# A change to a kernel

A Trainium2 kernel in Tile for eight cores. Each change is traced through the code before it is run; then its result is given, and at the end why.

## The inputs

From the reference program:

~~~python
D_MODEL = 1024
BATCH = 1
SEQ = 1024
DEPTH = 1
N_META = 16
Q_BLOCK = 128
N_DIFF_HEADS = 4
DIFF_QK_DIM = 64
DIFF_V_DIM = 2 * DIFF_QK_DIM
DIFF_WIDTH = N_DIFF_HEADS * DIFF_V_DIM
N_SB_HEADS = 8
SB_HEAD_DIM = 64
SB_WIDTH = N_SB_HEADS * SB_HEAD_DIM
MIX_WIDTH = DIFF_WIDTH + SB_WIDTH
PROJ_SIZES = (
    N_DIFF_HEADS * 2 * DIFF_QK_DIM,
    N_DIFF_HEADS * 2 * DIFF_QK_DIM,
    N_DIFF_HEADS * DIFF_V_DIM,
    N_SB_HEADS * SB_HEAD_DIM,
    N_SB_HEADS * SB_HEAD_DIM,
    N_SB_HEADS * SB_HEAD_DIM,
)
PROJ_WIDTH = sum(PROJ_SIZES)
D_FF = 2816
CONV_WIDTH = 3
EPS = 1e-6
kernel_name = "hymba_diffattn_stickbreaking_convffn"
_drawn_inputs = setup_float32
def setup_float32(seed: int = 0) -> dict:
    key = jax.random.key(0)
    ks = jax.random.split(key, 16)
    f32 = jnp.float32
    nrm = lambda k, shape, s: jax.random.normal(k, shape, f32) * s
    return {
        "x": nrm(ks[0], (BATCH, SEQ, D_MODEL), 1.0),
        "meta_tokens": nrm(ks[1], (N_META, D_MODEL), 1.0),
        "g_attn": 1.0 + nrm(ks[2], (DEPTH, D_MODEL), 0.02),
        "w_in": nrm(ks[3], (DEPTH, D_MODEL, PROJ_WIDTH), D_MODEL ** -0.5),
        "lam_q1": nrm(ks[4], (DEPTH, DIFF_QK_DIM), 0.1),
        "lam_k1": nrm(ks[5], (DEPTH, DIFF_QK_DIM), 0.1),
        "lam_q2": nrm(ks[6], (DEPTH, DIFF_QK_DIM), 0.1),
        "lam_k2": nrm(ks[7], (DEPTH, DIFF_QK_DIM), 0.1),
        "g_diff": 1.0 + nrm(ks[8], (DEPTH, DIFF_V_DIM), 0.02),
        "g_sb": 1.0 + nrm(ks[9], (DEPTH, SB_HEAD_DIM), 0.02),
        "w_out": nrm(ks[10], (DEPTH, MIX_WIDTH, D_MODEL), MIX_WIDTH ** -0.5),
        "g_ffn": 1.0 + nrm(ks[11], (DEPTH, D_MODEL), 0.02),
        "w_up": nrm(ks[12], (DEPTH, D_MODEL, 2 * D_FF), D_MODEL ** -0.5),
        "conv_w": nrm(ks[13], (DEPTH, CONV_WIDTH, 2 * D_FF), CONV_WIDTH ** -0.5),
        "conv_b": nrm(ks[14], (DEPTH, 2 * D_FF), 0.01),
        "w_down": nrm(ks[15], (DEPTH, D_FF, D_MODEL), D_FF ** -0.5),
        "g_final": 1.0 + nrm(jax.random.fold_in(key, 99), (D_MODEL,), 0.02),
    }
def setup_float32(seed=0):
    import zlib
    import numpy as np
    out = dict(_drawn_inputs(seed))
    spreads = {}
    factors = {'lam_k1': 3.76,
     'lam_q2': 3.955,
     'g_diff': 5.873,
     'g_sb': 4.522,
     'g_ffn': 4.637,
     'conv_b': 8.0,
     'g_final': 2.858}
    for name, (base, spread) in spreads.items():
        noise = np.random.default_rng([zlib.crc32(name.encode()), seed]).standard_normal(out[name].shape)
        drawn = base * np.exp(spread * noise) if base else spread * noise
        out[name] = __import__('jax').numpy.asarray(drawn.astype(out[name].dtype))
    for name, factor in factors.items():
        out[name] = (out[name] * factor).astype(out[name].dtype)
    return out
def setup_inputs():
    return {k: jnp.asarray(v).astype(jnp.bfloat16) for k, v in setup_float32(0).items()}
~~~

## The kernel

This version passes the check below.

~~~python
import math
import numpy as np
import ml_dtypes
from concourse import mybir
import concourse.bass as bass
BF = mybir.dt.bfloat16
F32 = mybir.dt.float32
ALU = mybir.AluOpType
ACT = mybir.ActivationFunctionType
AX = mybir.AxisListType
ENG = mybir.EngineType
P = 128
L = 1040
LP = 1152
NM = 16
D = 1024
KC = D // P
DFF = 2816
NJ = DFF // P
NT = 9
EPS = 1e-6
LAM_INIT = 0.8 - 0.6 * math.exp(-0.3 * 0)
NEG = -1e30
TH = 64
T = TH + 2
CW = 512
CLO = (NM, NM + CW)
NP_ = NJ // 2
def input_shard_spec():
    return {}
def _tables():
    bf = ml_dtypes.bfloat16
    r = np.arange(P)
    mask_s = np.where(r[None, :] > r[:, None], NEG, 0.0)
    mask_t = np.where(r[:, None] > r[None, :], NEG, 0.0)
    mask_ts = np.where(r[:, None] >= r[None, :], NEG, 0.0)
    nincl = np.where(r[:, None] >= r[None, :], -1.0, 0.0)
    w = np.zeros((P, 256))
    w[:, 128] = 1.0
    w[:, 160] = 1.0
    b64 = np.kron(np.eye(2), np.ones((64, 64))) / 64.0
    b128 = np.ones((P, P)) / 128.0
    b1024 = np.ones((P, P)) / 1024.0
    parts = (("mask_ts", mask_ts), ("mask_s", mask_s), ("mask_t", mask_t), ("nincl", nincl), ("w", w),
             ("b64", b64), ("b128", b128), ("b1024", b1024))
    const = np.concatenate([a for _, a in parts], axis=1)
    offs = {}
    o = 0
    for name, a in parts:
        offs[name] = (o, a.shape[1])
        o += a.shape[1]
    t = np.arange(L)
    hi, lo = (t // 8) * 8, t % 8
    alq = np.zeros((8, 4, L))
    alk = np.zeros((8, 4, L))
    sel = np.zeros((8, P, T + 2))
    for c in range(8):
        s = 4.0 ** -(c // 2 + 1)
        alq[c, 0] = 1
        alq[c, 1] = 1
        alq[c, 2] = -s * hi
        alq[c, 3] = -s * lo
        alk[c, 0] = s * hi
        alk[c, 1] = s * lo
        alk[c, 2] = 1
        alk[c, 3] = 1
        for j in range(TH):
            sel[c, j, 2 + j] = 1.0
        for j in range(2):
            sel[c, TH + j, j] = 1.0 if c == 0 else 0.0
            sel[c, TH + 2 + j, j] = 0.0 if c == 0 else 1.0
        sel[c, :, T] = (r // 64 == c % 2)
    ksel = np.zeros((64, LP))
    blk = np.arange(LP) // P
    for rr in range(9):
        ksel[rr] = np.where(rr > blk, -1.0, 0.0)
        ksel[32 + rr] = ksel[rr]
    return ksel.astype(bf), np.eye(P).astype(bf), const.astype(bf), offs, alq.astype(bf), alk.astype(bf), sel.astype(bf)
def kernel(tc, ins, outs):
    nc = tc.nc
    out = outs[0]
    V, S, G, TE, SP = nc.vector, nc.scalar, nc.gpsimd, nc.tensor, nc.sync
    ksel, idt, const, offs, alq, alk, selt = _tables()
    ksel_d = nc.inline_tensor(ksel, name="k_ksel")
    id_d = nc.inline_tensor(idt, name="k_id")
    const_d = nc.inline_tensor(const, name="k_const")
    alq_d = nc.inline_tensor(alq, name="k_alq")
    alk_d = nc.inline_tensor(alk, name="k_alk")
    sel_d = nc.inline_tensor(selt, name="k_sel")
    x = ins["x"].rearrange("o s d -> (o s) d")
    meta = ins["meta_tokens"]
    w_in = ins["w_in"].rearrange("o k n -> (o k) n").rearrange("(c p) n -> p c n", p=P)
    w_up = ins["w_up"].rearrange("o k n -> (o k) n").rearrange("(c p) n -> p c n", p=P)
    w_out = ins["w_out"].rearrange("o k n -> (o k) n").rearrange("(c p) n -> p c n", p=P)
    w_dn = ins["w_down"].rearrange("o k n -> (o k) n").rearrange("(c p) n -> p c n", p=P)
    cp = tc.alloc_tile_pool(name="const", bufs=1)
    mp = tc.alloc_tile_pool(name="main", bufs=1)
    pp = tc.alloc_tile_pool(name="psum", bufs=1, space=bass.MemoryType.PSUM)
    def wtile():
        return pp.tile([P, 512], F32, name="w", tag="w", bufs=5)
    def acctile():
        return pp.tile([P, 512], F32, name="acc", tag="acc", bufs=3)
    ctx = tc.manual_schedule()
    ctx.__enter__()
    idb = cp.tile([P, P], BF, name="idb")
    ident = idb[:]
    cst = cp.tile([P, const.shape[1]], BF, name="cst")
    def C(name):
        o, n = offs[name]
        return cst[:, o:o + n]
    w_off = offs["w"][0]
    ga = cp.tile([8, P], BF, name="ga")
    wv = mp.tile([P, KC, 192], BF, name="wv", tag="wv")
    wqk = mp.tile([P, KC, 256], BF, name="wqk", tag="wqk")
    row = lambda ap: ap.rearrange("o (c p) -> (o c) p", p=P)
    warm = mp.tile([P, 512], BF, name="warm", tag="spA")
    V.memset(warm[:], 0.0)
    apid = nc.scalar.partition_id()
    gpid = nc.gpsimd.partition_id()
    S.dma_start(ga[:], row(ins["g_attn"]))
    S.dma_start(wv[:, :, 64:192], w_in[:, :, bass.ds((apid >> 1) * 128 + 1024, 128)])
    S.dma_start(wv[:, :, 0:64], w_in[:, :, bass.ds(apid * 64 + 2560, 64)])
    S.preload_act_table(ACT.Softplus)
    G.dma_start(wqk[:, :, 0:64], w_in[:, :, bass.ds(gpid * 64, 64)])
    G.dma_start(wqk[:, :, 64:128], w_in[:, :, bass.ds(gpid * 64 + 1536, 64)])
    xa = mp.tile([P, 4, D], BF, name="xa", tag="xa")
    xb = mp.tile([P, 4, D], BF, name="xb", tag="xb")
    x8 = mp.tile([P, D], BF, name="x8", tag="x8")
    xt = [xa[:, i, :] for i in range(4)] + [xb[:, i, :] for i in range(4)] + [x8[:]]
    for i in range(NT):
        if i == 0:
            SP.dma_start(xt[i][0:NM, :], meta[:, :])
            SP.dma_start(xt[i][NM:P, :], x[0:P - NM, :])
        else:
            n = P if i < 8 else NM
            SP.dma_start(xt[i][:n, :], x[P * i - NM:P * i - NM + n, :])
        if i == 0:
            SP.dma_start(idb[:], id_d[:, :])
        if i == 3:
            spid = nc.sync.partition_id()
            SP.dma_start(wqk[:, :, 128:192], w_in[:, :, bass.ds(spid * 64 + 512, 64)])
            SP.dma_start(wqk[:, :, 192:256], w_in[:, :, bass.ds(spid * 64 + 2048, 64)])
    pw = pp.tile([P, 512], F32, name="w", tag="w", bufs=5)
    for i in range(12):
        TE.matmul(pw[:], lhsT=warm[:, 0:P], rhs=warm[:], start=True, stop=True)
    qk4 = mp.tile([P, 4, LP], BF, name="qk4", tag="qk4")
    q_aug, k_aug, q_s, k_st = (qk4[:, i, :] for i in range(4))
    V.memset(q_aug[64:128, :], 0.0)
    V.memset(k_aug[64:128, :], 0.0)
    V.memset(k_aug[96:97, :], 1.0)
    V.memset(q_s[0:64, :], 0.0)
    V.memset(k_aug[0:64, L:], 0.0)
    V.memset(k_st[64:128, L:], 0.0)
    epsc = cp.tile([P, 1], F32, name="epsc")
    V.memset(epsc[:], EPS)
    nhalf = cp.tile([P, 1], F32, name="nhalf")
    V.memset(nhalf[:], -0.5)
    ones = cp.tile([P, P], BF, name="ones")
    V.memset(ones[:], 1.0)
    vec = cp.tile([P, 256], BF, name="vec")
    V.memset(vec[:], 0.0)
    sel = cp.tile([P, T + 2], BF, name="sel")
    emask = cp.tile([P, 1], F32, name="emask")
    lamt = cp.tile([P, 4, 64], BF, name="lamt")
    xo = [cp.tile([P, D], BF, name="xoA"), cp.tile([P, D], BF, name="xoB")]
    SP.dma_start(q_aug[64:68, :L], alq_d[bass.ds(spid, 1), :, :].rearrange("o r l -> (o r) l"))
    SP.dma_start(k_aug[64:68, :L], alk_d[bass.ds(spid, 1), :, :].rearrange("o r l -> (o r) l"))
    SP.dma_start(k_st[0:64, :], ksel_d[:, :])
    SP.dma_start(cst[:], const_d[:, :])
    wo_t = mp.tile([P, KC, D], BF, name="wo_t", tag="wo")
    cw = ins["conv_w"].rearrange("o k n -> (o k) n")
    smalls = [(sel[:], sel_d[bass.ds(spid, 1), :, :].rearrange("o r l -> (o r) l")),
              (vec[8:16, 0:P], row(ins["g_ffn"])),
              (vec[16:17, 0:P], ins["g_diff"][:, :]),
              (vec[17:18, 0:64], ins["g_sb"][:, :]),
              (vec[17:18, 64:128], ins["g_sb"][:, :]),
              (vec[18:62, 0:P], row(ins["conv_b"])),
              (vec[62:106, 0:P], row(cw[0:1, :])),
              (vec[0:44, P:256], row(cw[1:2, :])),
              (vec[44:88, P:256], row(cw[2:3, :])),
              (vec[88:96, P:256], ins["g_final"].rearrange("(c p) -> c p", p=P))]
    for i, nm in enumerate(("lam_q1", "lam_q2", "lam_k1", "lam_k2")):
        smalls.append((lamt[:, i, :], ins[nm][0:1, :].broadcast_to([P, 64])))
    smalls += [(xo[0][0:TH, :], x[bass.ds(spid * TH, TH), :]),
               (xo[0][TH:TH + 2, :], meta[NM - 2:NM, :]),
               (xo[0][TH + 2:TH + 4, :], x[bass.ds(((spid + 15) % 16) * TH + TH - 2, 2), :]),
               (xo[1][0:T, :], x[bass.ds(spid * TH + (CW - 2), T), :])]
    for c in range(0, KC, 2):
        SP.dma_start(wo_t[:, c:c + 2, :], w_out[:, c:c + 2, :])
        for dst, src in smalls[:4]:
            SP.dma_start(dst, src)
        smalls = smalls[4:]
    for dst, src in smalls:
        SP.dma_start(dst, src)
    wu_t = {}
    wd_t = {}
    def load_up(g, view):
        wu_t[g] = view
        for h in range(2):
            for c in range(0, KC, 4):
                SP.dma_start(view[:, c:c + 4, h, :], w_up[:, c:c + 4, h * DFF + g * 256:h * DFF + (g + 1) * 256])
    def load_dn(g, view):
        vs = view if isinstance(view, list) else [view[:, 0, :], view[:, 1, :]]
        wd_t[g] = vs
        for j in range(2):
            SP.dma_start(vs[j], w_dn[:, g * 2 + j, :])
    def up_tile(tag):
        return mp.tile([P, KC, 2, 256], BF, name="wu", tag=tag)[:]
    def dn_tile(tag):
        return mp.tile([P, 2, D], BF, name="wd", tag=tag)[:]
    NE = 6
    for g in range(NE):
        load_up(g, up_tile(f"wu{g}"))
        load_dn(g, dn_tile(f"wd{g}"))
    pg = wtile()
    TE.matmul(pg[:, 0:8], lhsT=ga[:], rhs=idb[0:8, 0:8], start=True, stop=True)
    g_attn = cp.tile([P, 8], F32, name="g_attn")
    V.tensor_copy(g_attn[:], pg[:, 0:8])
    def wv_scale():
        for c in range(KC):
            V.tensor_scalar(wv[:, c, :], wv[:, c, :], g_attn[:, c:c + 1], None, op0=ALU.mult)
    xnT = mp.tile([P, KC, L], BF, name="xnT", tag="xnT")
    vall = mp.tile([P, NT, 258], BF, name="vall", tag="vall")
    V.memset(vall[:, 8, 0:256], 0.0)
    V.memset(vall[:, :, 256:257], 1.0)
    mtok = lambda i: P if i < 8 else NM
    rss = {}
    def norm_t(i):
        n = mtok(i)
        ss = mp.tile([P, 1], F32, name="ss", tag="ss", bufs=9)
        junk = mp.tile([P, D], BF, name="junk", tag="junk", bufs=1)
        S.activation(junk[:n, :], xt[i][:n, :], ACT.Square, accum_out=ss[:n, :])
        rs = mp.tile([P, 1], F32, name="rs", tag="rs", bufs=9)
        ms = mp.tile([P, 1], F32, name="ms", tag="ms", bufs=9)
        G.tensor_scalar(ms[:n, :], ss[:n, :], 1.0 / D, EPS, op0=ALU.mult, op1=ALU.add)
        G.tensor_tensor(rs[:n, :], ms[:n, :], nhalf[:n, 0:1], op=ALU.pow)
        rss[i] = rs
    dgs = {}
    def diag(i):
        n = mtok(i)
        dg = mp.tile([P, P], BF, name="dg", tag="dg", bufs=5)
        V.tensor_scalar(dg[:n, :n], idb[:n, :n], rss[i][:n, :], None, op0=ALU.mult)
        dgs[i] = dg
    def trans(i):
        n = mtok(i)
        dg = dgs[i]
        for h in range(2):
            pt = wtile()
            ptv = pt[:].rearrange("p (c t) -> p c t", c=4)
            for c in range(4):
                cc = h * 4 + c
                TE.matmul(ptv[:, c, :n], lhsT=xt[i][:n, cc * P:(cc + 1) * P], rhs=dg[:n, :n], start=True, stop=True)
            if h == 1 and i % 2 == 1:
                S.activation(xnT[:, h * 4:h * 4 + 4, i * P:i * P + n], ptv[:, :, :n], ACT.Copy)
            else:
                V.tensor_copy(xnT[:, h * 4:h * 4 + 4, i * P:i * P + n], ptv[:, :, :n])
    def vproj(i):
        n = mtok(i)
        pv = wtile()
        for c in range(KC):
            TE.matmul(pv[:n, :192], lhsT=xnT[:, c, i * P:i * P + n], rhs=wv[:, c, :], start=c == 0, stop=c == KC - 1)
        S.activation(vall[:n, i, 64:256], pv[:n, :192], ACT.Copy)
        G.tensor_copy(vall[:n, i, 0:64], vall[:n, i, 64:128])
    def qk_group(lo, hi):
        n = hi - lo
        pq = acctile()
        for c in range(KC):
            TE.matmul(pq[:, :n], lhsT=wqk[:, c, 0:128], rhs=xnT[:, c, lo:hi], start=(c == 0), stop=(c == KC - 1))
        V.tensor_scalar(q_s[64:128, lo:hi], pq[64:128, :n], 0.125, None, op0=ALU.mult)
        V.tensor_scalar(q_aug[0:64, lo:hi], pq[0:64, :n], 0.125, None, op0=ALU.mult)
        pk = acctile()
        for c in range(KC):
            TE.matmul(pk[:, :n], lhsT=wqk[:, c, 128:256], rhs=xnT[:, c, lo:hi], start=(c == 0), stop=(c == KC - 1))
        S.activation(k_st[64:128, lo:hi], pk[64:128, :n], ACT.Copy)
        S.activation(k_aug[0:64, lo:hi], pk[0:64, :n], ACT.Copy)
    def blocks(ch):
        lo = CLO[ch]
        res = []
        for b in range(5 if ch == 0 else 9):
            q0 = max(lo, b * P)
            c0 = q0 - lo
            n = CW - c0
            diag = b * P + P > lo
            m0 = q0 - b * P
            dn = min(P - m0, n) if diag else 0
            res.append((b, c0, n, m0, dn))
        return res
    spA = mp.tile([P, 1408], BF, name="spA", tag="spA")
    spB = mp.tile([P, 3456], BF, name="spB", tag="spB")
    sp_ap = {}
    def z_mm(pz, ch, b, c0, n, m0, dn, stop):
        q0 = CLO[ch] + c0
        TE.matmul(pz[:, :n], lhsT=k_st[:, b * P:(b + 1) * P], rhs=q_s[:, q0:q0 + n], start=True, stop=stop and not dn)
        if dn:
            TE.matmul(pz[:, :dn], lhsT=ident, rhs=C("mask_ts")[:, m0:m0 + dn], start=False, stop=stop)
    def z_ext(pz, stop):
        TE.matmul(pz[:, 16:18], lhsT=k_st[:, 0:P], rhs=q_s[:, 14:16], start=True, stop=False)
        TE.matmul(pz[:, 16:18], lhsT=ident, rhs=C("mask_ts")[:, 14:16], start=False, stop=stop)
    zoff = [0, 0]
    def z_units(ch):
        def unit(b, c0, n, m0, dn):
            buf = (spA, spB)[ch]
            o = zoff[ch]
            pz = wtile()
            z_mm(pz, ch, b, c0, n, m0, dn, True)
            nn = n
            if ch == 0 and b == 4:
                z_ext(pz, True)
                nn = n + 2
            S.activation(buf[:, o:o + nn], pz[:, :nn], ACT.Softplus)
            sp_ap[ch, b] = buf[:, o:o + nn]
            zoff[ch] += nn
        return [lambda a=a: unit(*a) for a in blocks(ch)]
    NMX = {0: 5, 1: 4}
    mpart = [mp.tile([P, 5, 3], F32, name=f"mpart{i}") for i in range(2)]
    negm = [mp.tile([P, 5], BF, name=f"negm{i}") for i in range(2)]
    for ch in range(2):
        V.memset(mpart[ch][:], -3e38)
        V.memset(negm[ch][:], 0.0)
    def max_units(ch):
        def unit(i, q0, qn, kend, pi, k0):
            kn = min(512, kend - k0)
            ps = wtile()
            m0 = max(k0, kend - qn)
            has = m0 < k0 + kn
            TE.matmul(ps[:qn, :kn], lhsT=q_aug[:, q0:q0 + qn], rhs=k_aug[:, k0:k0 + kn], start=True, stop=not has)
            if has:
                TE.matmul(ps[:qn, m0 - k0:kn], lhsT=ident[:, :qn], rhs=C("mask_s")[:, m0 - kend + qn:k0 + kn - kend + qn],
                          start=False, stop=True)
            V.reduce_max(mpart[ch][:qn, i, pi:pi + 1], ps[:qn, :kn], axis=AX.X)
        us = []
        for i in range(NMX[ch]):
            q0 = CLO[ch] + i * P if i < 4 else 0
            qn = P if i < 4 else NM
            kend = q0 + qn
            for pi, k0 in enumerate(range(0, kend, 512)):
                us.append(lambda a=(i, q0, qn, kend, pi, k0): unit(*a))
        us.append(lambda: V.tensor_reduce(negm[ch][:, 0:NMX[ch]], mpart[ch][:, 0:NMX[ch], :], axis=AX.X, op=ALU.max, negate=True))
        return us
    def run(us):
        for u in us:
            u()
    def weave(*lists):
        items = []
        for li, us in enumerate(lists):
            for k, u in enumerate(us):
                items.append(((k + 0.5) / len(us), li, u))
        for _, _, u in sorted(items, key=lambda t: t[:2]):
            u()
    def max_put(ch):
        lo = CLO[ch]
        pm = wtile()
        for i in range(4):
            TE.matmul(pm[:, i * P:(i + 1) * P], lhsT=negm[ch][:, i:i + 1].broadcast_to([P, P]), rhs=ident, start=True, stop=True)
        V.tensor_copy(q_aug[96:97, lo:lo + CW], pm[96:97, :])
        if ch == 0:
            pe = wtile()
            TE.matmul(pe[:, 0:NM], lhsT=negm[ch][:, 4:5].broadcast_to([P, P]), rhs=idb[:, 0:NM], start=True, stop=True)
            V.tensor_copy(q_aug[96:97, 0:NM], pe[96:97, 0:NM])
    def h_pass(ch):
        pc = acctile()
        bl = blocks(ch)
        for b, c0, n, m0, dn in bl:
            TE.matmul(pc[:, c0:], lhsT=cst[:, w_off + 128 - b:w_off + 256 - b], rhs=sp_ap[ch, b][:, :n],
                      start=b == bl[0][0], stop=b == bl[-1][0])
        hq = q_s[0:64, CLO[ch]:CLO[ch] + CW]
        V.tensor_copy(hq, pc[0:64, :])
        V.tensor_tensor(hq[32:64, :], pc[32:64, :], hq[32:64, :], op=ALU.subtract)
    slotA = cp.tile([P, 8, 2, T], BF, name="slotA")
    recvA = cp.tile([P, 8, 2, T], BF, name="recvA")
    slotB = [cp.tile([P, 8, T], BF, name=f"slotB{i}") for i in range(2)]
    recvB = [cp.tile([P, 8, T], BF, name=f"recvB{i}") for i in range(2)]
    slot = [[slotA[:, :, 0, :], slotA[:, :, 1, :]], [t[:] for t in slotB]]
    recv = [[recvA[:, :, 0, :], recvA[:, :, 1, :]], [t[:] for t in recvB]]
    def to_slot(ch, ty, writer):
        sl = slot[ch][ty]
        writer(sl[:, :, 2:T], lambda a: a[:, 0:CW].rearrange("p (s t) -> p s t", s=8))
        put_halo(ch, ty)
    def put_halo(ch, ty):
        sl = slot[ch][ty]
        V.tensor_copy(sl[:, 1:8, 0:2], sl[:, 0:7, TH:T])
        if ch == 1:
            V.tensor_copy(sl[:, 0, 0:2], slot[0][ty][:, 7, TH:T])
    LAGA = 2
    def sb_pass(ch):
        bl = blocks(ch)
        po = acctile()
        pbs = {}
        def score(k):
            b, c0, n, m0, dn = bl[k]
            last = b == bl[-1][0]
            ps = wtile()
            z_mm(ps, ch, b, c0, n, m0, dn, False)
            TE.matmul(ps[:, :n], lhsT=C("nincl"), rhs=sp_ap[ch, b][:, :n], start=False, stop=True)
            nn = n
            if ch == 0 and last:
                z_ext(ps, False)
                TE.matmul(ps[:, 16:18], lhsT=C("nincl"), rhs=sp_ap[ch, b][:, 16:18], start=False, stop=True)
                nn = n + 2
            pb = mp.tile([P, 528], BF, name="pb", tag="pb", bufs=4)
            S.activation(pb[:, :nn], ps[:, :nn], ACT.Exp)
            pbs[k] = pb
        def val(k):
            b, c0, n, m0, dn = bl[k]
            sv = lambda bb: vall[:, bb, 0:128]
            TE.matmul(po[:, c0:], lhsT=sv(b), rhs=pbs[k][:, :n], start=k == 0, stop=k == len(bl) - 1)
            if ch == 0 and k == len(bl) - 1:
                pe = wtile()
                TE.matmul(pe[:, 0:2], lhsT=sv(0), rhs=pbs[k][:, 16:18], start=True, stop=True)
                V.tensor_scalar(slot[0][1][:, 0, 0:2], pe[:, 0:2], emask[:, 0:1], None, op0=ALU.mult)
        for k in range(len(bl) + LAGA):
            if k < len(bl):
                score(k)
            if k >= LAGA:
                val(k - LAGA)
        to_slot(ch, 1, lambda o, v: V.tensor_scalar(o, v(po), emask[:, 0:1], None, op0=ALU.mult))
    def diff_pass(ch, hooks={}, tail=None):
        bl = blocks(ch)
        lo = CLO[ch]
        pa = [acctile()[:, 0:258].rearrange("p (j d) -> p j d", j=2) for _ in range(2)]
        pbs = {}
        ext = {}
        def score(k):
            b, c0, n, m0, dn = bl[k]
            ps = wtile()
            TE.matmul(ps[:, :n], lhsT=k_aug[:, b * P:(b + 1) * P], rhs=q_aug[:, lo + c0:lo + CW], start=True, stop=not dn)
            if dn:
                TE.matmul(ps[:, :dn], lhsT=ident, rhs=C("mask_t")[:, m0:m0 + dn], start=False, stop=True)
            nn = n
            if ch == 0 and k == len(bl) - 1:
                TE.matmul(ps[:, 16:18], lhsT=k_aug[:, 0:P], rhs=q_aug[:, 14:16], start=True, stop=False)
                TE.matmul(ps[:, 16:18], lhsT=ident, rhs=C("mask_t")[:, 14:16], start=False, stop=True)
                nn = n + 2
            pb = mp.tile([P, 528], BF, name="pb", tag="pb", bufs=4)
            if c0:
                G.memset(pb[:, 0:16], 0.0)
            S.activation(pb[:, 16:16 + nn], ps[:, :nn], ACT.Exp)
            pbs[k] = pb
        def val(k):
            b, c0, n, m0, dn = bl[k]
            last = k == len(bl) - 1
            for j in range(c0 // P, 4):
                o = 16 + j * P - c0
                p0 = 0 if o >= 16 else 96
                TE.matmul(pa[j // 2][p0:P, j % 2, :], lhsT=pbs[k][:, o + p0:o + P], rhs=vall[:, b, 128:257],
                          start=k == 0 and j % 2 == 0, stop=False)
            for h in range(2):
                if k == len(bl) - 3 + 2 * h:
                    TE.matmul(pa[h][:, 0, 0:1], lhsT=cst[:, w_off:w_off + P], rhs=ones[:, 0:1], start=False, stop=True)
            if ch == 0 and last:
                pe = wtile()
                TE.matmul(pe[:, 0:2], lhsT=ones[:], rhs=pbs[k][:, 32:34], start=True, stop=True)
                TE.matmul(pe[:, 2:4], lhsT=vall[:, 0, 128:256], rhs=pbs[k][:, 32:34], start=True, stop=True)
                ext["pe"] = pe
        for k in range(len(bl) + LAGA):
            if k < len(bl):
                score(k)
            if k >= LAGA:
                val(k - LAGA)
            if k in hooks:
                hooks[k]()
        rl = mp.tile([P, 6], F32, name="rl", tag="rl", bufs=1)
        on = mp.tile([P, 4, P], BF, name="on", tag="on", bufs=1)
        if ch == 0:
            V.reciprocal(rl[:, 4:6], ext["pe"][:, 0:2])
            V.tensor_tensor(slot[0][0][:, 0, 0:2], ext["pe"][:, 2:4], rl[:, 4:6], op=ALU.mult)
        pt = [wtile(), wtile()]
        for h in range(2):
            V.reciprocal(rl[:, 2 * h:2 * h + 2], pa[h][:, :, 128])
            for j in range(2):
                if h == 0:
                    S.activation(on[:, j, :], pa[0][:, j, 0:P], ACT.Copy, scale=rl[:, j:j + 1])
                else:
                    V.tensor_scalar(on[:, 2 + j, :], pa[1][:, j, 0:P], rl[:, 2 + j:3 + j], None, op0=ALU.mult)
            for j in range(2):
                TE.matmul(pt[h][:, j * P:(j + 1) * P], lhsT=on[:, 2 * h + j, :], rhs=ident, start=True, stop=True)
        sl = slot[ch][0]
        for h in range(2):
            o, v = sl[:, 4 * h:4 * h + 4, 2:T], pt[h][:, 0:256].rearrange("p (s t) -> p s t", s=4)
            if h == 0:
                S.activation(o, v, ACT.Copy)
            else:
                V.tensor_copy(o, v)
        if ch == 1:
            S.preload_act_table(ACT.Silu)
        put_halo(ch, 0)
    def wqk_scale():
        for c in range(KC):
            V.tensor_scalar(wqk[:, c, :], wqk[:, c, :], g_attn[:, c:c + 1], None, op0=ALU.mult)
    norm_t(0)
    norm_t(1)
    diag(0)
    trans(0)
    norm_t(2)
    diag(1)
    trans(1)
    norm_t(3)
    wv_scale()
    diag(2)
    vproj(0)
    trans(2)
    norm_t(4)
    vproj(1)
    diag(3)
    trans(3)
    norm_t(5)
    norm_t(6)
    diag(4)
    wqk_scale()
    diag(5)
    trans(4)
    vproj(2)
    norm_t(7)
    norm_t(8)
    vproj(3)
    diag(6)
    trans(5)
    qk_group(0, 512)
    vproj(4)
    diag(7)
    diag(8)
    trans(6)
    qk_group(512, 640)
    vproj(5)
    trans(7)
    trans(8)
    weave(z_units(0), max_units(0))
    vproj(6)
    vproj(7)
    qk_group(640, 1040)
    vproj(8)
    load_up(6, up_tile("xa"))
    load_dn(6, dn_tile("wqk"))
    load_up(7, up_tile("xb"))
    load_dn(7, [mp.tile([P, D], BF, name="wd7a", tag="x8")[:], mp.tile([P, D], BF, name="wd7b", tag="wv")[:]])
    load_dn(9, dn_tile("junk"))
    wux = mp.tile([P, 2, KC, 2, 256], BF, name="wux", tag="xnT")
    load_up(8, wux[:, 0])
    load_up(9, wux[:, 1])
    V.tensor_copy(emask[:], sel[:, T:T + 1])
    h_pass(0)
    weave(z_units(1), max_units(1))
    max_put(0)
    pt = wtile()
    TE.matmul(pt[:, 0:P], lhsT=vec[:, 0:P], rhs=ident, start=True, stop=True)
    TE.matmul(pt[:, P:256], lhsT=vec[:, P:256], rhs=ident, start=True, stop=True)
    vcol = cp.tile([P, 256], F32, name="vcol")
    V.tensor_copy(vcol[:], pt[:, 0:256])
    g_ffn = vcol[:, 8:16]
    gds = cp.tile([P, 2], F32, name="gds")
    V.tensor_scalar(gds[:, 0:1], vcol[:, 16:17], 1.0 - LAM_INIT, None, op0=ALU.mult)
    V.tensor_copy(gds[:, 1:2], vcol[:, 17:18])
    cb = vcol[:, 18:62]
    cws = [vcol[:, 62:106], vcol[:, 128:172], vcol[:, 172:216]]
    g_fin = vcol[:, 216:224]
    gff = cp.tile([P, KC, T], BF, name="gff")
    V.tensor_copy(gff[:], g_ffn[:, :, None].broadcast_to([P, KC, T]))
    gfi = cp.tile([P, KC, TH], BF, name="gfi")
    V.tensor_copy(gfi[:], g_fin[:, :, None].broadcast_to([P, KC, TH]))
    lprod = cp.tile([P, 2, 64], F32, name="lprod")
    V.tensor_tensor(lprod[:], lamt[:, 0:2, :], lamt[:, 2:4, :], op=ALU.mult)
    lsum = cp.tile([P, 2], F32, name="lsum")
    V.tensor_reduce(lsum[:], lprod[:], axis=AX.X, op=ALU.add)
    S.preload_act_table_set("natural_log_exp_and_others")
    sb_pass(0)
    h_pass(1)
    max_put(1)
    diff_pass(0)
    lam_e = cp.tile([P, 2], F32, name="lam_e")
    S.activation(lam_e[:], lsum[:], ACT.Exp)
    nlam = cp.tile([P, 1], F32, name="nlam")
    V.tensor_sub(nlam[:], lam_e[:, 1:2], lam_e[:, 0:1])
    V.tensor_scalar(nlam[:], nlam[:], -LAM_INIT, None, op0=ALU.add)
    st = [{}, {}]
    def rms_col(src, n):
        me = mp.tile([P, 12], F32, name="me", tag="me", bufs=2)
        V.tensor_scalar(me[:T, :n], src, EPS, None, op0=ALU.add)
        rm = mp.tile([P, 12], BF, name="rm", tag="rm", bufs=2)
        G.tensor_tensor(rm[:T, :n], me[:T, :n], nhalf[:T, 0:1].broadcast_to([T, n]), op=ALU.pow)
        return rm
    def mix_alloc(ch):
        s = st[ch]
        s["cat"] = mp.tile([P, 8, T], BF, name="cat", tag="cat", bufs=1)
        s["sq"] = mp.tile([P, 8, T], BF, name="sq", tag="sq", bufs=1)
        s["mT"] = mp.tile([P, 8, T], BF, name="mT", tag="mT", bufs=1)
        s["rr"] = [None, None]
        s["hp"] = [None, None]
        s["hT"] = mp.tile([P, 8, T], BF, name=f"hT{ch}")
    def mix_a(ch, ty):
        s = st[ch]
        rv = recv[ch][ty]
        hs = slice(4 * ty, 4 * ty + 4)
        cat = s["cat"][:, hs, :]
        if ty == 0:
            V.scalar_tensor_tensor(cat, rv[:, 1::2, :], nlam[:, 0:1], rv[:, 0::2, :], op0=ALU.mult, op1=ALU.add)
        else:
            V.tensor_add(cat, rv[:, 0::2, :], rv[:, 1::2, :])
        V.tensor_tensor(s["sq"][:, hs, :], cat, cat, op=ALU.mult)
    def mix_ms0():
        s = st[0]
        rln = mp.tile([P, 8, T], F32, name="rln", tag="rln", bufs=1)
        for h in range(2):
            pt = wtile()
            TE.matmul(pt[:, :4 * T], lhsT=C("b128" if h == 0 else "b64"), rhs=s["sq"][:, 4 * h:4 * h + 4, :], start=True, stop=True)
            S.activation(rln[:, 4 * h:4 * h + 4, :].rearrange("p a t -> p (a t)"), pt[:, :4 * T], ACT.Ln, bias=epsc[:])
        S.activation(rln[:], rln[:], ACT.Exp, scale=-0.5)
        s["rr"] = [rln[:, 0:4, :], rln[:, 4:8, :]]
    def mix_ms1(ty):
        s = st[1]
        pt = wtile()
        for c in range(4):
            if ty == 0:
                TE.matmul(pt[:T, c:c + 1], lhsT=s["sq"][:, c, :], rhs=C("b128")[:, 0:1], start=True, stop=True)
            else:
                TE.matmul(pt[:T, 2 * c:2 * c + 2], lhsT=s["sq"][:, 4 + c, :], rhs=C("b64")[:, 0::64], start=True, stop=True)
        n = 4 if ty == 0 else 8
        s["rm", ty] = rms_col(pt[:T, 0:n], n)
    def mix_rr1(ty):
        s = st[1]
        rm = s["rm", ty]
        pr = wtile()
        for c in range(4):
            if ty == 0:
                TE.matmul(pr[:, c * T:(c + 1) * T], lhsT=rm[:T, c:c + 1].broadcast_to([T, P]), rhs=idb[:T, :T], start=True, stop=True)
            else:
                for u in range(2):
                    TE.matmul(pr[u * 64:(u + 1) * 64, c * T:(c + 1) * T],
                              lhsT=rm[:T, 2 * c + u:2 * c + u + 1].broadcast_to([T, 64]), rhs=idb[:T, :T], start=True, stop=True)
        s["rr"][ty] = pr[:, :4 * T].rearrange("p (c t) -> p c t", c=4)
    def mix_m(ch, ty):
        s = st[ch]
        hs = slice(4 * ty, 4 * ty + 4)
        V.scalar_tensor_tensor(s["mT"][:, hs, :], s["cat"][:, hs, :], gds[:, ty:ty + 1], s["rr"][ty], op0=ALU.mult, op1=ALU.mult)
    def mix_x(ch, h):
        s = st[ch]
        hp = s["hp"][h] = acctile()
        for n_ in range(4):
            sl = slice((h * 4 + n_) * P, (h * 4 + n_ + 1) * P)
            dst = hp[:, n_ * T:(n_ + 1) * T]
            if ch == 0:
                TE.matmul(dst, lhsT=xo[0][:TH + 4, sl], rhs=sel[:TH + 4, 0:T], start=n_ == 0, stop=False)
            else:
                TE.matmul(dst, lhsT=xo[1][:T, sl], rhs=idb[:T, 0:T], start=n_ == 0, stop=False)
    def mix_b(ch, h, tys, last):
        s = st[ch]
        hp = s["hp"][h]
        cs = [4 * ty + c for ty in tys for c in range(4)]
        for n_ in range(4):
            sl = slice((h * 4 + n_) * P, (h * 4 + n_ + 1) * P)
            for c in cs:
                TE.matmul(hp[:, n_ * T:(n_ + 1) * T], lhsT=wo_t[:, c, sl], rhs=s["mT"][:, c, :], start=False,
                          stop=last and c == cs[-1] and n_ == 3)
    def mix_be(ch, h):
        s = st[ch]
        hp = s["hp"][h]
        hs = slice(4 * h, 4 * h + 4)
        if h == 0:
            s["sq2"] = mp.tile([P, 8, T], BF, name="sq2", tag="sq", bufs=1)
        hT, sq2 = s["hT"], s["sq2"]
        V.tensor_copy(hT[:, hs, :].rearrange("p a t -> p (a t)"), hp[:, :4 * T])
        V.tensor_tensor(sq2[:, hs, :], hT[:, hs, :], hT[:, hs, :], op=ALU.mult)
    def mix_c(ch):
        s = st[ch]
        hg = mp.tile([P, 8, T], BF, name="hg", tag="cat", bufs=1)
        V.tensor_tensor(hg[:], s["hT"][:], gff[:], op=ALU.mult)
        pss = wtile()
        s["hg"] = hg
        if ch == 0:
            for n_ in range(KC):
                TE.matmul(pss[:, :T], lhsT=C("b1024"), rhs=s["sq2"][:, n_, :], start=n_ == 0, stop=n_ == KC - 1)
            r2 = mp.tile([P, T], F32, name="r2", tag="r2")
            r2b = mp.tile([P, T], BF, name="r2b", tag="r2b")
            S.activation(r2[:], pss[:, :T], ACT.Ln, bias=epsc[:])
            S.activation(r2b[:], r2[:], ACT.Exp, scale=-0.5)
            s["r2"] = r2b[:]
        else:
            for n_ in range(KC):
                TE.matmul(pss[:T, 0:1], lhsT=s["sq2"][:, n_, :], rhs=C("b1024")[:, 0:1], start=n_ == 0, stop=n_ == KC - 1)
            s["rm2"] = rms_col(pss[:T, 0:1], 1)
    def mix_d(ch):
        s = st[ch]
        if ch == 1:
            pr = wtile()
            TE.matmul(pr[:, :T], lhsT=s["rm2"][:T, 0:1].broadcast_to([T, P]), rhs=idb[:T, :T], start=True, stop=True)
            s["r2"] = pr[:, :T]
        xn2 = mp.tile([P, 8, T], BF, name=f"xn2{ch}")
        V.tensor_tensor(xn2[:], s["hg"][:], s["r2"][:, None, :].broadcast_to([P, 8, T]), op=ALU.mult)
        s["xn2"] = xn2
    def ffn_start(ch):
        s = st[ch]
        s["y"] = acctile()
        for n_ in range(KC):
            TE.matmul(s["y"][:, n_ * TH:(n_ + 1) * TH], lhsT=ident, rhs=s["hT"][:, n_, 2:T], start=n_ == 0, stop=False)
        s["a"] = {}
    def up(ch, g):
        s = st[ch]
        pu = wtile()
        puv = pu[:, 0:4 * T].rearrange("p (a t) -> p a t", a=4)
        for a in range(4):
            jj, h = a // 2, a % 2
            for c in range(KC):
                TE.matmul(puv[:, a, :], lhsT=wu_t[g][:, c, h, jj * P:(jj + 1) * P], rhs=s["xn2"][:, c, :],
                          start=c == 0, stop=c == KC - 1)
        s["pu", g] = pu
    def up_post(ch, g):
        s = st[ch]
        pu = s["pu", g]
        u2 = mp.tile([P, 2, 2, TH], BF, name="u2", tag="u2", bufs=4)
        u0 = mp.tile([P, 2, 2, TH], BF, name="u0", tag="u0", bufs=3)
        m1 = mp.tile([P, 2, 2, TH], BF, name="m1", tag="m1", bufs=2)
        m2 = mp.tile([P, 2, 2, TH], BF, name="m2", tag="m2", bufs=2)
        pv4 = pu[:, 0:4 * T].rearrange("p (j h t) -> p j h t", j=2, h=2)
        for a in range(4):
            jj, h = a // 2, a % 2
            k = h * NJ + 2 * g + jj
            S.activation(u0[:, jj, h, :], pv4[:, jj, h, 0:TH], ACT.Identity, scale=cws[0][:, k:k + 1], bias=cb[:, k:k + 1])
        for m, tap in ((m1, 1), (m2, 2)):
            wb = cws[tap].rearrange("p (h j) -> p j h", h=2)[:, 2 * g:2 * g + 2, :, None].broadcast_to([P, 2, 2, TH])
            V.tensor_tensor(m[:], pv4[:, :, :, tap:tap + TH], wb, op=ALU.mult)
        V.tensor_tensor(m1[:], m1[:], u0[:], op=ALU.add)
        V.tensor_tensor(u2[:], m1[:], m2[:], op=ALU.add)
        s["u2", g] = u2
    def glu(ch, g):
        s = st[ch]
        u2 = s["u2", g]
        sg = mp.tile([P, 2, TH], BF, name="sg", tag="sg", bufs=3)
        S.activation(sg[:], u2[:, :, 0], ACT.Silu)
        a = mp.tile([P, 2, TH], BF, name="act", tag="act", bufs=6)
        V.tensor_tensor(a[:], sg[:], u2[:, :, 1], op=ALU.mult)
        s["a"][g] = a
    def down(ch, g):
        s = st[ch]
        for jj in range(2):
            for n_ in range(KC):
                TE.matmul(s["y"][:, n_ * TH:(n_ + 1) * TH], lhsT=wd_t[g][jj][:, n_ * P:(n_ + 1) * P], rhs=s["a"][g][:, jj, :],
                          start=False, stop=g == NP_ - 1 and jj == 1 and n_ == KC - 1)
    def fin_a(ch):
        s = st[ch]
        yv = s["y"][:].rearrange("p (c t) -> p c t", c=KC)
        s["ysq"] = mp.tile([P, KC, TH], BF, name="ysq", tag="sq", bufs=1)
        S.activation(s["ysq"][:], yv, ACT.Square)
        s["yg"] = mp.tile([P, KC, TH], BF, name="yg", tag="mT", bufs=1)
        V.tensor_tensor(s["yg"][:], yv, gfi[:], op=ALU.mult)
    def fin_b(ch):
        s = st[ch]
        ps = wtile()
        for hc in range(2):
            for n_ in range(KC):
                TE.matmul(ps[hc * TH:(hc + 1) * TH, 0:1], lhsT=s["ysq"][:, n_, :], rhs=ones[:, 0:1], start=n_ == 0, stop=n_ == KC - 1)
        fm = mp.tile([P, 1], F32, name="fm", tag="fm")
        V.tensor_scalar(fm[:], ps[:, 0:1], 1.0 / D, EPS, op0=ALU.mult, op1=ALU.add)
        s["fr"] = mp.tile([P, 1], F32, name="fr", tag="fr")
        G.tensor_tensor(s["fr"][:], fm[:], nhalf[:, 0:1], op=ALU.pow)
        s["yp"] = [wtile(), wtile()]
        for n_ in range(KC):
            hc, u = n_ // 4, n_ % 4
            TE.matmul(s["yp"][u // 2][hc * TH:(hc + 1) * TH, (u % 2) * P:(u % 2 + 1) * P], lhsT=s["yg"][:, n_, :], rhs=ident,
                      start=True, stop=True)
    def fin_c(ch):
        s = st[ch]
        s["yo"] = mp.tile([P, 512], BF, name="yo", tag=f"yo{ch}")
        V.tensor_scalar(s["yo"][:, 0:256], s["yp"][0][:, 0:256], s["fr"][:, 0:1], None, op0=ALU.mult)
        S.activation(s["yo"][:, 256:512], s["yp"][1][:, 0:256], ACT.Copy, scale=s["fr"][:, 0:1])
    def store(ch, every, eng):
        ov = out.rearrange("o (z r t) d -> (o z) t r d", z=2, r=8)
        for hc in range(2):
            eng[hc].dma_start(ov[ch, :, :, hc * 512:(hc + 1) * 512], every[hc * TH:(hc + 1) * TH, :, :])
    cctx = tc.collective(replica_groups=[list(range(8))], shared_outs=[recvA[:], recvB[0][:], recvB[1][:]], sems=3)
    cc = cctx.__enter__()
    r0, r1, r2 = cc.sems
    fl = lambda t: t[:].rearrange("p r y t -> p r (y t)")
    i0 = cc.remote_dma_broadcast_einops(fl(recvA), fl(slotA), remote_sem=r0, rearrange="R p S f -> S p R f")
    sb_pass(1)
    i1 = cc.remote_dma_broadcast_einops(recvB[1][:], slotB[1][:], remote_sem=r1, rearrange="R p S f -> S p R f")
    def hook_a():
        cc.wait_inc(r0, i0, acquire=[recvA[:]])
        mix_alloc(0)
        mix_a(0, 0)
        mix_a(0, 1)
        mix_ms0()
    def hook_m():
        mix_m(0, 0)
        mix_m(0, 1)
    def hook_b(h):
        mix_x(0, h)
        mix_b(0, h, (0, 1), True)
        mix_be(0, h)
    diff_pass(1, {3: hook_a, 5: hook_m, 6: lambda: hook_b(0), 7: lambda: hook_b(1), 8: lambda: mix_c(0), 10: lambda: mix_d(0)})
    i2 = cc.remote_dma_broadcast_einops(recvB[0][:], slotB[0][:], remote_sem=r2, rearrange="R p S f -> S p R f")
    ffn_start(0)
    seq = [(c, g) for c in range(2) for g in range(NP_)]
    LAG = 4
    ev = [None, None]
    def send(ch, tag, eng):
        ev[ch] = mp.tile([P, 8, 512], BF, name=f"ev{ch}", tag=tag)
        with tc.collective(replica_groups=[list(range(8))], shared_outs=[ev[ch][:]], sems=1) as c2:
            (rv,) = c2.sems
            inc = c2.remote_dma_broadcast_einops(ev[ch][:], st[ch]["yo"][:], remote_sem=rv, repeat="R p f -> S p R f")
            c2.wait_inc(rv, inc, acquire=[ev[ch][:]])
        store(ch, ev[ch], eng)
    for i in range(len(seq) + LAG):
        if i == 0:
            cc.wait_inc(r1, i1, acquire=[recvB[1][:]])
            mix_alloc(1)
            mix_a(1, 1)
        if i == NP_:
            ffn_start(1)
        if i < len(seq):
            up(*seq[i])
        if i == 1:
            mix_ms1(1)
            mix_x(1, 0)
            mix_x(1, 1)
        if i == 4:
            mix_rr1(1)
            mix_m(1, 1)
        if i == 5:
            mix_ms1(0)
        if i == 7:
            mix_rr1(0)
            mix_m(1, 0)
        if i == 8:
            for h in range(2):
                mix_b(1, h, (0,), True)
                mix_be(1, h)
        if i == 9:
            mix_c(1)
        if i == 10:
            mix_d(1)
        if i < len(seq):
            up_post(*seq[i])
        if 1 <= i <= len(seq):
            glu(*seq[i - 1])
        if i == 2:
            cc.wait_inc(r2, i2, acquire=[recvB[0][:]])
            mix_a(1, 0)
            cctx.__exit__(None, None, None)
            late = [up_tile("qk4"), dn_tile("spB"), dn_tile("spA")]
            V.memset(late[0][0:1, 0, 0, 0:1], 0.0)
            load_up(10, late[0])
            load_dn(8, late[1])
            load_dn(10, late[2])
        if i == 5:
            mix_b(1, 0, (1,), False)
            mix_b(1, 1, (1,), False)
        if i >= LAG:
            down(*seq[i - LAG])
        if i == NP_ + LAG:
            fin_a(0)
        if i == NP_ + LAG + 2:
            fin_b(0)
        if i == NP_ + LAG + 3:
            fin_c(0)
            send(0, "wo", (SP, SP))
    fin_a(1)
    fin_b(1)
    fin_c(1)
    send(1, "wu0", (SP, S))
    ctx.__exit__(None, None, None)
    pp.release()
    mp.release()
    cp.release()
~~~

## The check

Each version is built for the chip and then run in the instruction-level simulator with its race detector on. The run must end, and the outputs must be finite and agree with the reference within bounds. A version can fail by a data race, a semaphore race, a deadlock, NaN or inf, wrong values, a read of memory that it has not written, or a refusal by the build. The simulator fills memory that was never written with NaN and refuses most reads of bytes that still belong to an earlier tile. Tile gives a tile its slot at its first write; tiles of one tag take their slots in the order in which the code first writes them, while other ready work may be reordered; a deadlock over slots is found when the kernel is built.

## Change 1, to the kernel above

~~~diff
--- before.py
+++ after.py
@@ -347,6 +347,13 @@
                 items.append(((k + 0.5) / len(us), li, u))
         for _, _, u in sorted(items, key=lambda t: t[:2]):
             u()
+    def sched(*lists):
+        items = []
+        for li, (pos, step, us) in enumerate(lists):
+            for k, u in enumerate(us):
+                items.append((pos + step * k, li, u))
+        for _, _, u in sorted(items, key=lambda t: t[:2]):
+            u()
     def max_put(ch):
         lo = CLO[ch]
         pm = wtile()
@@ -358,7 +365,7 @@
             TE.matmul(pe[:, 0:NM], lhsT=negm[ch][:, 4:5].broadcast_to([P, P]), rhs=idb[:, 0:NM], start=True, stop=True)
             V.tensor_copy(q_aug[96:97, 0:NM], pe[96:97, 0:NM])
     def h_pass(ch):
-        pc = acctile()
+        pc = wtile() if ch else acctile()
         bl = blocks(ch)
         for b, c0, n, m0, dn in bl:
             TE.matmul(pc[:, c0:], lhsT=cst[:, w_off + 128 - b:w_off + 256 - b], rhs=sp_ap[ch, b][:, :n],
@@ -382,9 +389,9 @@
         if ch == 1:
             V.tensor_copy(sl[:, 0, 0:2], slot[0][ty][:, 7, TH:T])
     LAGA = 2
-    def sb_pass(ch):
+    def sb_steps(ch):
         bl = blocks(ch)
-        po = acctile()
+        st_ = {}
         pbs = {}
         def score(k):
             b, c0, n, m0, dn = bl[k]
@@ -397,27 +404,32 @@
                 z_ext(ps, False)
                 TE.matmul(ps[:, 16:18], lhsT=C("nincl"), rhs=sp_ap[ch, b][:, 16:18], start=False, stop=True)
                 nn = n + 2
-            pb = mp.tile([P, 528], BF, name="pb", tag="pb", bufs=4)
+            pb = mp.tile([P, 528], BF, name="pb", tag="pb", bufs=6)
             S.activation(pb[:, :nn], ps[:, :nn], ACT.Exp)
             pbs[k] = pb
         def val(k):
             b, c0, n, m0, dn = bl[k]
             sv = lambda bb: vall[:, bb, 0:128]
+            if k == 0:
+                st_["po"] = acctile()
+            po = st_["po"]
             TE.matmul(po[:, c0:], lhsT=sv(b), rhs=pbs[k][:, :n], start=k == 0, stop=k == len(bl) - 1)
             if ch == 0 and k == len(bl) - 1:
                 pe = wtile()
                 TE.matmul(pe[:, 0:2], lhsT=sv(0), rhs=pbs[k][:, 16:18], start=True, stop=True)
                 V.tensor_scalar(slot[0][1][:, 0, 0:2], pe[:, 0:2], emask[:, 0:1], None, op0=ALU.mult)
-        for k in range(len(bl) + LAGA):
+        def step(k):
             if k < len(bl):
                 score(k)
             if k >= LAGA:
                 val(k - LAGA)
-        to_slot(ch, 1, lambda o, v: V.tensor_scalar(o, v(po), emask[:, 0:1], None, op0=ALU.mult))
-    def diff_pass(ch, hooks={}, tail=None):
+        def fin():
+            to_slot(ch, 1, lambda o, v: V.tensor_scalar(o, v(st_["po"]), emask[:, 0:1], None, op0=ALU.mult))
+        return [lambda k=k: step(k) for k in range(len(bl) + LAGA)] + [fin]
+    def diff_steps(ch):
         bl = blocks(ch)
         lo = CLO[ch]
-        pa = [acctile()[:, 0:258].rearrange("p (j d) -> p j d", j=2) for _ in range(2)]
+        pa = []
         pbs = {}
         ext = {}
         def score(k):
@@ -431,7 +443,7 @@
                 TE.matmul(ps[:, 16:18], lhsT=k_aug[:, 0:P], rhs=q_aug[:, 14:16], start=True, stop=False)
                 TE.matmul(ps[:, 16:18], lhsT=ident, rhs=C("mask_t")[:, 14:16], start=False, stop=True)
                 nn = n + 2
-            pb = mp.tile([P, 528], BF, name="pb", tag="pb", bufs=4)
+            pb = mp.tile([P, 528], BF, name="pb", tag="pb", bufs=6)
             if c0:
                 G.memset(pb[:, 0:16], 0.0)
             S.activation(pb[:, 16:16 + nn], ps[:, :nn], ACT.Exp)
@@ -439,6 +451,8 @@
         def val(k):
             b, c0, n, m0, dn = bl[k]
             last = k == len(bl) - 1
+            if k == 0:
+                pa.extend(acctile()[:, 0:258].rearrange("p (j d) -> p j d", j=2) for _ in range(2))
             for j in range(c0 // P, 4):
                 o = 16 + j * P - c0
                 p0 = 0 if o >= 16 else 96
@@ -452,38 +466,39 @@
                 TE.matmul(pe[:, 0:2], lhsT=ones[:], rhs=pbs[k][:, 32:34], start=True, stop=True)
                 TE.matmul(pe[:, 2:4], lhsT=vall[:, 0, 128:256], rhs=pbs[k][:, 32:34], start=True, stop=True)
                 ext["pe"] = pe
-        for k in range(len(bl) + LAGA):
+        def step(k):
             if k < len(bl):
                 score(k)
             if k >= LAGA:
                 val(k - LAGA)
-            if k in hooks:
-                hooks[k]()
-        rl = mp.tile([P, 6], F32, name="rl", tag="rl", bufs=1)
-        on = mp.tile([P, 4, P], BF, name="on", tag="on", bufs=1)
-        if ch == 0:
-            V.reciprocal(rl[:, 4:6], ext["pe"][:, 0:2])
-            V.tensor_tensor(slot[0][0][:, 0, 0:2], ext["pe"][:, 2:4], rl[:, 4:6], op=ALU.mult)
-        pt = [wtile(), wtile()]
-        for h in range(2):
-            V.reciprocal(rl[:, 2 * h:2 * h + 2], pa[h][:, :, 128])
-            for j in range(2):
-                if h == 0:
+        fs = {}
+        def fin1():
+            rl = mp.tile([P, 6], F32, name="rl", tag="rl", bufs=1)
+            on = fs["on"] = mp.tile([P, 4, P], BF, name="on", tag="on", bufs=1)
+            if ch == 0:
+                V.reciprocal(rl[:, 4:6], ext["pe"][:, 0:2])
+                V.tensor_tensor(slot[0][0][:, 0, 0:2], ext["pe"][:, 2:4], rl[:, 4:6], op=ALU.mult)
+            for h in range(2):
+                V.reciprocal(rl[:, 2 * h:2 * h + 2], pa[h][:, :, 128])
+            for j in range(4):
+                if j < 2:
                     S.activation(on[:, j, :], pa[0][:, j, 0:P], ACT.Copy, scale=rl[:, j:j + 1])
                 else:
-                    V.tensor_scalar(on[:, 2 + j, :], pa[1][:, j, 0:P], rl[:, 2 + j:3 + j], None, op0=ALU.mult)
-            for j in range(2):
-                TE.matmul(pt[h][:, j * P:(j + 1) * P], lhsT=on[:, 2 * h + j, :], rhs=ident, start=True, stop=True)
-        sl = slot[ch][0]
-        for h in range(2):
-            o, v = sl[:, 4 * h:4 * h + 4, 2:T], pt[h][:, 0:256].rearrange("p (s t) -> p s t", s=4)
-            if h == 0:
-                S.activation(o, v, ACT.Copy)
-            else:
-                V.tensor_copy(o, v)
-        if ch == 1:
-            S.preload_act_table(ACT.Silu)
-        put_halo(ch, 0)
+                    V.tensor_scalar(on[:, j, :], pa[1][:, j - 2, 0:P], rl[:, j:j + 1], None, op0=ALU.mult)
+        def fin2():
+            pt = fs["pt"] = [wtile(), wtile()]
+            for h in range(2):
+                for j in range(2):
+                    TE.matmul(pt[h][:, j * P:(j + 1) * P], lhsT=fs["on"][:, 2 * h + j, :], rhs=ident, start=True, stop=True)
+            sl = slot[ch][0]
+            for h in range(2):
+                o, v = sl[:, 4 * h:4 * h + 4, 2:T], pt[h][:, 0:256].rearrange("p (s t) -> p s t", s=4)
+                if h == 0:
+                    S.activation(o, v, ACT.Copy)
+                else:
+                    V.tensor_copy(o, v)
+            put_halo(ch, 0)
+        return [lambda k=k: step(k) for k in range(len(bl) + LAGA)] + [fin1, fin2]
     def wqk_scale():
         for c in range(KC):
             V.tensor_scalar(wqk[:, c, :], wqk[:, c, :], g_attn[:, c:c + 1], None, op0=ALU.mult)
@@ -524,11 +539,9 @@
     vproj(5)
     trans(7)
     trans(8)
-    weave(z_units(0), max_units(0))
-    vproj(6)
-    vproj(7)
     qk_group(640, 1040)
-    vproj(8)
+    sched((0, 1, z_units(0) + [lambda: h_pass(0)] + z_units(1)), (0.5, 0.8, max_units(0) + [lambda: max_put(0)] + max_units(1)),
+          (0.7, 3, [lambda i=i: vproj(i) for i in (6, 7, 8)]))
     load_up(6, up_tile("xa"))
     load_dn(6, dn_tile("wqk"))
     load_up(7, up_tile("xb"))
@@ -538,9 +551,6 @@
     load_up(8, wux[:, 0])
     load_up(9, wux[:, 1])
     V.tensor_copy(emask[:], sel[:, T:T + 1])
-    h_pass(0)
-    weave(z_units(1), max_units(1))
-    max_put(0)
     pt = wtile()
     TE.matmul(pt[:, 0:P], lhsT=vec[:, 0:P], rhs=ident, start=True, stop=True)
     TE.matmul(pt[:, P:256], lhsT=vec[:, P:256], rhs=ident, start=True, stop=True)
@@ -562,10 +572,7 @@
     lsum = cp.tile([P, 2], F32, name="lsum")
     V.tensor_reduce(lsum[:], lprod[:], axis=AX.X, op=ALU.add)
     S.preload_act_table_set("natural_log_exp_and_others")
-    sb_pass(0)
-    h_pass(1)
-    max_put(1)
-    diff_pass(0)
+    sched((0, 1, sb_steps(0)), (0.5, 1, diff_steps(0)), (3.7, 1.5, [lambda: max_put(1), lambda: h_pass(1)]))
     lam_e = cp.tile([P, 2], F32, name="lam_e")
     S.activation(lam_e[:], lsum[:], ACT.Exp)
     nlam = cp.tile([P, 1], F32, name="nlam")
@@ -633,7 +640,7 @@
         V.scalar_tensor_tensor(s["mT"][:, hs, :], s["cat"][:, hs, :], gds[:, ty:ty + 1], s["rr"][ty], op0=ALU.mult, op1=ALU.mult)
     def mix_x(ch, h):
         s = st[ch]
-        hp = s["hp"][h] = acctile()
+        hp = s["hp"][h] = acctile() if ch or not h else wtile()
         for n_ in range(4):
             sl = slice((h * 4 + n_) * P, (h * 4 + n_ + 1) * P)
             dst = hp[:, n_ * T:(n_ + 1) * T]
@@ -769,9 +776,10 @@
     cc = cctx.__enter__()
     r0, r1, r2 = cc.sems
     fl = lambda t: t[:].rearrange("p r y t -> p r (y t)")
+    incs = {}
     i0 = cc.remote_dma_broadcast_einops(fl(recvA), fl(slotA), remote_sem=r0, rearrange="R p S f -> S p R f")
-    sb_pass(1)
-    i1 = cc.remote_dma_broadcast_einops(recvB[1][:], slotB[1][:], remote_sem=r1, rearrange="R p S f -> S p R f")
+    def send_sb():
+        incs[1] = cc.remote_dma_broadcast_einops(recvB[1][:], slotB[1][:], remote_sem=r1, rearrange="R p S f -> S p R f")
     def hook_a():
         cc.wait_inc(r0, i0, acquire=[recvA[:]])
         mix_alloc(0)
@@ -785,9 +793,15 @@
         mix_x(0, h)
         mix_b(0, h, (0, 1), True)
         mix_be(0, h)
-    diff_pass(1, {3: hook_a, 5: hook_m, 6: lambda: hook_b(0), 7: lambda: hook_b(1), 8: lambda: mix_c(0), 10: lambda: mix_d(0)})
-    i2 = cc.remote_dma_broadcast_einops(recvB[0][:], slotB[0][:], remote_sem=r2, rearrange="R p S f -> S p R f")
+    d1 = diff_steps(1)
+    sb1 = sb_steps(1) + [send_sb]
+    D0 = len(sb1) - 3.5
+    sched((0, 1, sb1), (D0, 1, d1[:-2]), (D0 + 3.2, 1, [hook_a]), (D0 + 5.2, 1, [hook_m]),
+          (D0 + 6.2, 1, [lambda: hook_b(0), lambda: hook_b(1)]), (D0 + 8.4, 1, [lambda: mix_c(0)]), (D0 + 10.2, 1, [lambda: mix_d(0)]))
+    d1[-2]()
     ffn_start(0)
+    def send_diff():
+        incs[2] = cc.remote_dma_broadcast_einops(recvB[0][:], slotB[0][:], remote_sem=r2, rearrange="R p S f -> S p R f")
     seq = [(c, g) for c in range(2) for g in range(NP_)]
     LAG = 4
     ev = [None, None]
@@ -800,13 +814,17 @@
         store(ch, ev[ch], eng)
     for i in range(len(seq) + LAG):
         if i == 0:
-            cc.wait_inc(r1, i1, acquire=[recvB[1][:]])
+            cc.wait_inc(r1, incs[1], acquire=[recvB[1][:]])
             mix_alloc(1)
             mix_a(1, 1)
         if i == NP_:
             ffn_start(1)
         if i < len(seq):
             up(*seq[i])
+        if i == 0:
+            d1[-1]()
+            send_diff()
+            S.preload_act_table(ACT.Silu)
         if i == 1:
             mix_ms1(1)
             mix_x(1, 0)
@@ -832,7 +850,7 @@
         if 1 <= i <= len(seq):
             glu(*seq[i - 1])
         if i == 2:
-            cc.wait_inc(r2, i2, acquire=[recvB[0][:]])
+            cc.wait_inc(r2, incs[2], acquire=[recvB[0][:]])
             mix_a(1, 0)
             cctx.__exit__(None, None, None)
             late = [up_tile("qk4"), dn_tile("spB"), dn_tile("spA")]
~~~

### Trace

1. Hunks in order.
 - `sched` is added: it sorts units by `(pos + step * k, li)`.
 - `h_pass(1)` takes a `w` bank instead of an `acc` bank.
 - `sb_pass` and `diff_pass` become lists of steps. Their `acc` tiles are obtained in `val(0)`. `pb` goes from 4 to 6 buffers. The end of the diff pass splits into `fin1` and `fin2`.
 - `qk_group(640, 1040)` moves ahead of the z and max units, and vproj 6 to 8, `h_pass(0)` and `max_put(0)` join that schedule.
 - `sb_steps(0)` and `diff_steps(0)` are interleaved with `max_put(1)` and `h_pass(1)`.
 - `mix_x(0, 1)` takes a `w` bank.
 - `sb_steps(1)`, the start of `diff_steps(1)` and the hooks are interleaved. `fin2`, the i2 send and the Silu preload move into i == 0 of the FFN loop. `incs` replaces i1 and i2.

2. First schedule. `z_units(0)` has 5 units at 0..4, `h_pass(0)` is at 5, and `z_units(1)` has 9 units at 6..14. `max_units(0)` has kend 144, 272, 400, 528, 16, so pieces 1+1+1+2+1, plus the reduce: 7 units at 0.5..5.3. `max_put(0)` is at 6.1. `max_units(1)` has 2+2+2+3 pieces and the reduce. vproj sits at 0.7, 3.7, 6.7.
 Do units read columns not yet projected? `z_units(1)` needs `k_st` and `q_s` up to 1040. `qk_group(640, 1040)` now stands before `sched`, and `trans(8)` before that, so `xnT` is complete.

3. Does `h_pass(0)` disturb z units by filling `q_s[0:64]`? It writes `CLO[0]:CLO[0] + CW`, columns 16..527, after all five ch 0 units. The ch 1 units read columns from 528, whose rows 0..63 still hold the memset zero. `z_ext` reads 14..15 and ran at unit 4.
 The same question for row 96 of `q_aug`: `max_put(0)` writes columns 0..527, and `max_units(1)` reads from 528, where row 96 is still 0. `negm[0]` comes from the reduce at 5.3, before 6.1. Both orders hold.

4. Re-use of input tiles: `load_up(6, up_tile("xa"))`, `dn_tile("wqk")`, the `wv` slot and the `xnT` slot are written by DMAs traced after `sched`, hence after vproj(8) and the last qk group. All earlier readers are traced before them, so Tile's releases cover them.

5. Second schedule. `sb_steps(0)` has 5 + LAGA = 7 steps and fin, at 0..7. `diff_steps(0)` has 7 steps, fin1 and fin2, at 0.5..8.5. `max_put(1)` is at 3.7 and `h_pass(1)` at 5.2.
 `acc` has 3 buffers. Position 2 takes `st_["po"]`; position 2.5 takes two for `pa`. That is three live. A fourth would deadlock; `h_pass(1)` uses `wtile() if ch`, so none is requested before fin at 7 and fin1 at 7.5 read them.

6. `w` banks, 5 in all. Each score uses one bank, consumed by its Exp. `h_pass(1)` holds one through its two Vector reads. `ext["pe"]` is filled at 6.5 and read in fin1 at 7.5; only fin at 7, with no `w` tile, lies between. `fin2` takes two. The count stays within five.

7. `pb` with 6 buffers. At sb step k the live tiles are sb k-1 and k-2, diff k-1 and k-2, plus the new one: five. The allocation six back is sb k-3, consumed by `val(k-3)` in step k-1. Are there unwritten columns? For diff k = 4, c0 = 496, so o = 16 + 384 - 496 = -96 and p0 = 96, giving columns 0..31. Columns 0..15 are filled by `G.memset`, 16..33 by Exp. With c0 = 0 the reads start at 16. The ext read 32:34 lies inside 16 + 18. Nothing unwritten is read.

8. Do `max_put(1)` and `h_pass(1)` come in time and harm nothing? They write columns 528..1039 of `q_aug` row 96 and `q_s`; the ch 0 passes read below 528. `negm[1]` and `sp_ap[1, b]` come from the first schedule. Ch 1 scores come in the third schedule, after both.

9. SBUF space, because 2 x 1056 = 2112 bytes per partition are added. With 32-byte padding, the `const` pool is 20672. `main`: wv 3072, wqk 4096, spA 4096, spB 6912, xa/xb/x8 18432, qk4 9216, wo 16384, wu 49152, wd 24576, xnT 16640, vall 4672, ss/rs/ms 864, junk 4096, dg 1280, mpart/negm 192, rl/on 1056, pb 6336, rln 2112, cat/sq/mT 3168, hT/xn2 4224, me/rm 192, r2/r2b 448, u2/u0/m1/m2 6656, sg/act 2304, fm/fr 64, yo 2048: 192288.
 Re-adding only the last groups: up to r2b the sum is 181216, then 6656 + 2304 + 64 + 2048 gives 192288. The total is 212960. That is 32 bytes to spare, so the sum needs a recheck.

10. Recheck by running total: 18176 after spB, 36608 after x8, 45824, 62208, 111360, 135936, 152576, 157248, 158112, 162208, 163488, 163680, 164736, 171072, 173184, 176352, 180576, 181216. The tail: u2 is 4 x 512 = 2048, u0 is 1536, m1 and m2 are 1024 each: 5632, not 6656. So 181216 + 5632 + 2304 + 64 + 2048 = 191264, and the total is 211936. About 1 KiB remains. It fits on the printed tiles, though any hidden allocation would eat the margin.

11. Third schedule. `sb1` has 11 steps, fin at 11 and send at 12: 13 items, so D0 = 9.5. The d1 steps run 9.5..19.5, hook_a 12.7, hook_m 14.7, hook_b 15.7 and 16.7, mix_c 17.9, mix_d 19.7. `acc`: po at 2, released by fin at 11; pa pair at 11.5; hp00 at 15.7 takes the third. hp01 is a `w` tile, held only within hook_b(1), which asks for no other. After `d1[-2]()` frees the pa pair, `ffn_start(0)` takes one, and `mix_x(1, 0)` and `mix_x(1, 1)` the other two at i = 1. `mix_be(1, h)` at i = 8 frees them before `ffn_start(1)` at i = 11. Slots come from a free pool, so y1 need not wait for y0.

12. Collectives. Order on each core: i0, i1 (position 12), wait r0 (12.7), wait r1 (i = 0), i2, wait r2 (i = 2). Can cores wait in a circle? r0 and r1 need only peers' i0 and i1, both issued before any wait; i2 now follows wait r1 but nothing in r1 depends on i2. Each sem has one send, so no other increment meets a wait. `incs[1]` and `incs[2]` are set before being read. `slotB[0]` is filled by `fin2` and `put_halo` before `send_diff`, including row 0 columns 0:2 from `slotA`.

13. Tiles across the delayed `fin2`. `on` has one buffer and no later writer. At i = 0 the `w` tiles are the up result and two pt: three. `mix_alloc(1)` rewrites cat, sq and mT after `mix_d(0)` at 19.7. Silu is preloaded after the last Ln and Exp of ch 0. `qk4`, `spA` and `spB` are reloaded at i = 2, after all readers.

14. Weighing: no order, slot or coverage fault is found. The riskiest change is three `acc` tiles live in the interleaved passes, closed by `pc = wtile() if ch else acctile()`. The remaining doubt is the roughly 1 KiB SBUF margin and the collective's hidden handling. The forecast is a pass.

Verdict before the run: it passes the check (chance of passing: 86 in 100).

### Result

The version passed the check.

## Why change 1 passed

A near version deadlocked:

~~~text
concourse.bass_interp.DeadlockException: Deadlock detected!
Tile acc_907 (needed by I-908, InstMatmult from kernel.py::371) is waiting for a slot of tag 'acc' (without tag= or offset=, a tile's tag is its name) of pool 'psum' (bufs=3); all of that tag's slots are held by acc_847, acc_855, acc_856.
If the tiles on a line above must be live at the same time, raise bufs= for their tag or give some of them another tag.
Core 0, ins I-909, InstMatmult from kernel.py::371 deadlocked waiting for instruction I-908, InstMatmult from kernel.py::371 to start in instruction I-909
[cut]
~~~

From that version to this one (the hunks that bear on the fault; 2 others are left out):

~~~diff
--- before.py
+++ after.py
@@ -366,5 +366,5 @@
             V.tensor_copy(q_aug[96:97, 0:NM], pe[96:97, 0:NM])
     def h_pass(ch):
-        pc = acctile()
+        pc = wtile() if ch else acctile()
         bl = blocks(ch)
         for b, c0, n, m0, dn in bl:
~~~

The tightest place is tag `acc` with `bufs=3` in `sched((0, 1, sb_steps(0)), (0.5, 1, diff_steps(0)), ...)`. `st_["po"]` is taken in `val(0)` at position 2, and the two `pa` tiles at 2.5. All three stay live until `fin` at 7 and `fin1` at 7.5 read them. `h_pass(1)` runs at 5.2. Its `pc = wtile() if ch else acctile()` takes a `w` bank there, so no fourth `acc` is asked for.

The near version had `pc = acctile()`. Its message names acc_907 waiting while acc_847, acc_855 and acc_856 hold all slots. The hunk header puts line 371 at the `TE.matmul(pc[:, c0:], ...)` of `h_pass`, so acc_907 is `pc`. The only `acc` tiles still unread at that point are `po` and the two `pa`, and the adjacent names acc_855 and acc_856 fit the pair that `pa.extend` takes. I-909 then waits for I-908 to start, so TensorE work queues behind the blocked matmul. The values still to come, `val` at 5.5, 6 and 6.5, must run before any slot is released: a cycle. The rule, from the message, is that a tag's tiles live at once may not exceed `bufs`.

The `pb` count does not make this cycle. With 4, the first write of a `pb` (the Exp, or the `G.memset` ahead of it) waits for a `val` whose matmuls need no new `pb` (not run alone).

The earlier kernel ran `sb_pass(0)`, `h_pass(1)`, `max_put(1)`, `diff_pass(0)` in turn, so `po` and `pc` were read before `pa` was requested.

On a chip. No chip run of this version is shown, and a pass in the simulator leaves that open.

The trace in hindsight. Step 5 decided it: three live `acc` tiles and `h_pass(1)` diverted to `w`. Step 9 is false: "u2/u0/m1/m2 6656" should be 2048 + 1536 + 1024 + 1024 = 5632, so its "192288", "212960" and "32 bytes to spare" become 191264, 211936 and about 900. Step 10 corrects all of these. 

Step 12 treats each `cc.wait_inc` as a place in the issue order; by default it executes nothing and holds later accesses to the `acquire=` buffers, so its conclusion stands. Step 11 rests on the builder's free pool of slots.

To carry over. When sequential passes are interleaved, count the accumulator tiles of each tag that are live at each position.
